# A change to a kernel

A Trainium2 kernel in raw Bass. Each change is traced through the code before it is run; then its result is given, and at the end why.

## The inputs

From the reference program:

~~~python
D_MODEL = 1024
BATCH = 1
SEQ = 256
DEPTH = 2
HEAD_DIM = 64
ROPE_DIM = HEAD_DIM // 4
ROPE_THETA = 500000.0
NORM_EPS = 1e-6
NEG_INF = -1e30
FORCE_SCORE = 1e6
NSA_HEADS = 8
NSA_KV_GROUPS = 2
NSA_HPG = NSA_HEADS // NSA_KV_GROUPS
CMP_LEN = 32
CMP_STRIDE = 16
SLC_BLOCK = 64
SLC_TOPK = 16
WINDOW = 512
FOX_HEADS = 8
Q_BLOCK = 128
SLC_SUB = 32
NSA_Q = NSA_HEADS * HEAD_DIM
NSA_KV = NSA_KV_GROUPS * HEAD_DIM
NSA_GATES = 3 * NSA_HEADS
FOX_W = FOX_HEADS * HEAD_DIM
A_SPLITS = (NSA_Q, NSA_KV, NSA_KV, NSA_KV, NSA_KV, NSA_KV, NSA_KV, NSA_GATES, FOX_W, FOX_W, FOX_W, FOX_HEADS)
IN_A_WIDTH = sum(A_SPLITS)
MIX_A_WIDTH = NSA_Q + FOX_W
GLA_HEADS = 4
GLA_DK = D_MODEL // 2
GLA_DV = D_MODEL
GLA_DK_HEAD = GLA_DK // GLA_HEADS
GLA_DV_HEAD = GLA_DV // GLA_HEADS
GLA_RANK = 16
GLA_TAU = 16.0
GLA_CHUNK = 64
C_SPLITS = (GLA_DK, GLA_DK, GLA_DV, GLA_DV, GLA_RANK)
IN_C_WIDTH = sum(C_SPLITS)
D_FF = ((8 * D_MODEL // 3 + 127) // 128) * 128
N_EXPERTS = 8
TOP_K = 2
~~~

The reference program's inputs, by name, type and shape:

~~~text
x: float32 [1, 256, 1024]
a_norm: float32 [1, 1024]
a_w_in: float32 [1, 1024, 2848]
a_q_norm: float32 [1, 64]
a_k_norm: float32 [1, 64]
a_pe_k: float32 [1, 32, 64]
a_pe_v: float32 [1, 32, 64]
a_cmp_k_w1: float32 [1, 2048, 64]
a_cmp_k_w2: float32 [1, 64, 64]
a_cmp_v_w1: float32 [1, 2048, 64]
a_cmp_v_w2: float32 [1, 64, 64]
a_gate_bias: float32 [1, 24]
a_fox_q_norm: float32 [1, 64]
a_fox_k_norm: float32 [1, 64]
a_fox_f_bias: float32 [1, 8]
a_w_out: float32 [1, 1024, 1024]
f_norm: float32 [1, 1024]
f_w_gate: float32 [1, 1024, 2816]
f_w_up: float32 [1, 1024, 2816]
f_w_down: float32 [1, 2816, 1024]
c_norm: float32 [1, 1024]
c_w_in: float32 [1, 1024, 3088]
c_w_a2: float32 [1, 16, 512]
c_b_a: float32 [1, 512]
c_o_norm: float32 [1, 256]
c_w_out: float32 [1, 1024, 1024]
m_norm: float32 [1, 1024]
m_router: float32 [1, 1024, 8]
m_w_gate: float32 [1, 8, 1024, 2816]
m_w_up: float32 [1, 8, 1024, 2816]
m_w_down: float32 [1, 8, 2816, 1024]
~~~

## The kernel

This version passes the check below. Parts that the changes do not touch are left out, as marked.

~~~python
from contextlib import ExitStack
from itertools import product
import concourse.bass as bass
import numpy as np
from concourse import mybir
F32 = mybir.dt.float32
F32R = mybir.dt.float32r
BF16 = mybir.dt.bfloat16
I32 = mybir.dt.int32
U32 = mybir.dt.uint32
ALU = mybir.AluOpType
ACT = mybir.ActivationFunctionType
AX = mybir.AxisListType
P = 128
SEQ, DM = 256, 1024
NT = SEQ // P
NK = DM // P
HD = 64
# ... lines 19 to 24 left out
CH = 256
NCH = DFF // CH
BLK = 512
UB = 4
RAW = 8
SPLIT = 4
NE = 8
# ... lines 32 to 35 left out
GH = 4
NLEV = 7
RING = 3
A_IN_CG, C_IN_CG = 6, 6
# ... lines 40 to 43 left out
U_C_IN = U_FFN + NCH * CHUNK_UNITS
U_C_OUT = U_C_IN + C_IN_CG * NK // UB
U_MOE = U_C_OUT + 2 * NK // UB
# ... lines 47 to 52 left out
C_ID, C_TRI, C_ONES, C_IOTA, C_LEV = 0, 128, 256, 384, 512
# ... lines 54 to 58 left out
C_REP = C_HMASK + 8
C_FOLD = C_REP + 2 * P
C_TOK = C_FOLD + NE
C_END = C_TOK + NT
R_QN, R_KN, R_FQ, R_FK, R_ON, R_GB, R_FB, R_EPS = 0, 64, 128, 129, 256, 258, 282, 130
R_NORM = 290
R_BA = R_NORM + 4 * NK
R_ROUTER = R_BA + GH
R_A1 = R_ROUTER + NK * NE
R_PE = R_A1 + NK * 16
R_END = R_PE + 2 * 16
# ... lines 70 to 110 left out
def trunk(nc, x_d, w_d, const_d, mask_d, small_d, comp_d, wa2_d, row_d, out_d):
    ctx = ExitStack()
    with ctx:
# ... lines 114 to 126 left out
        sw = sb("sw", [P, 384], F32R)
        cst = sb("cst", [P, C_END])
        msk_bits = sb("msk_bits", [P, 512 + P], mybir.dt.uint16)
        msk = msk_bits[:, :].bitcast(BF16)
        sml = sb("sml", [P, R_END])
        wa2 = sb("wa2", [32, 512])
        ss = sb("ss", [P, NT])
        rstd = sb("rstd", [P, NT])
# ... lines 135 to 138 left out
        mxi = sb("mxi", [P, 2, 8], U32)
# ... lines 140 to 143 left out
        class Carve:
            def __init__(self):
                self.at = 0
            def __call__(self, n, dt=F32):
                a = arena[:, self.at:self.at + n]
# ... lines 149 to 158 stand in the diff
        iota = cst[:, C_IOTA:C_IOTA + P]
        mident = msk[:, 512:512 + P]
        bank = [ctx.enter_context(nc.psum_tensor(f"bank{i}", [P, 512], F32)) for i in range(8)]
        c0 = Carve()
        front = c0(A_IN_CG * NT * BLK)
        proj4 = front.rearrange("p (c t n) -> p c t n", c=A_IN_CG, t=NT)
        proj = [proj4[:, i, :, :] for i in (5, 0, 2, 3, 4, 1)]
        qT = c0(4 * SEQ).rearrange("p (r n) -> p r n", r=4)
        keyT = c0(2 * SEQ).rearrange("p (b n) -> p b n", b=2)
# ... lines 168 to 232 left out
        hact = sb("hact", [P, 2, CH])
        h2_hi = sb("h2_hi", [P, 2, CH], F32R)
        h2_lo = sb("h2_lo", [P, 2, CH], F32R)
        picks = sb("picks", [P, 4, DM])
        hng = sb("hng", [P, NT, DM])
        y_hi = sb("y_hi", [P, DM], F32R)
# ... lines 239 to 244 stand in the diff
        tokens_d = nc.dram_tensor("tokens", (SEQ, DM), F32, kind="Internal").ap()
        sums_d = nc.dram_tensor("sums", (Y_NONE + 1, DM), F32, kind="Internal").ap()
        norm_row, zero_row = picks[:, 3, :], picks[0:1, 2, :]
        at_rank = picks[:, 0, 0:4 * P].rearrange("p (i n) -> p i n", i=4)
# ... lines 249 to 254 left out
        lg = cf(16).rearrange("p (t n) -> p t n", t=2)
        mx = cf(16).rearrange("p (t n) -> p t n", t=2)
        idf = cf(16).rearrange("p (t n) -> p t n", t=2)
        ee = cf(2)
        w12 = cf(4).rearrange("p (t n) -> p t n", t=2)
        oh = cf(2 * 16).rearrange("p (w t n) -> p w t n", w=2, t=2)
        gate = cf(24).rearrange("p (t n) -> p t n", t=2)
        slot = cf(24).rearrange("p (t n) -> p t n", t=2)
        picked = cf(16).rearrange("p (t n) -> p t n", t=2)
        cur = cf(4).rearrange("p (w t) -> p w t", w=2)
# ... lines 265 to 269 left out
        which, pos, rank_of, fits, kept, w_kept = (cf(4) for _ in range(6))
        sums_at = cf(4).bitcast(I32)
        ids = cf(2 * 16).rearrange("p (w t n) -> p w t n", w=2, t=2)
        slot_token = cf(NE).bitcast(I32)
        token_id = cst[:, C_TOK:C_TOK + NT]
        NAMES = """x_in x_in1 ident_in gain_in small_in block_in0 block_in1 block_in2 pair_in block_hi block_lo const_in tile0 half_rows late_in w_hi w_lo units_used x_ready ss rstd root_diag roots_psum roots
            hT_psum hT_hi hT sw_hi sw_lo
            dve_chain act_chain pool_chain
            y_hi xg_hi h2_hi m_h2_hi proj kc_psum kc blk hid hid_in tanh gelu cmp2
            cmp2_sb kcmp_ss kcmp_sqrt kcmp kcmpT_psum kcmpT vrep vbd squares head_ss head_sqrt head_done gate_z
# ... lines 280 to 288 stand in the diff
            return sum(NT * NK if j in GAINED else NT * 2 for j in range(g))
        def gain_col(g, k):
            return R_ON + k % 2 if g == 4 else R_NORM + NK * GAINED[g] + k
        def turned_at(g, t, k):
# ... lines 293 to 295 left out
        def in_psum(g, t, half):
            return 4 * g + (2 * half + t if g in HALF_MAJOR else 2 * t + half) + 1
# ... lines 298 to 326 left out
        def _(sp):
# ... lines 328 to 332 left out
            sp.dma_start(cst[:, C_ID:C_ID + P], const_d[:, C_ID:C_ID + P]).then_inc(S["ident_in"], 16)
            sp.dma_start(sml[:, R_NORM:R_NORM + 4 * NK], small_d[:, R_NORM:R_NORM + 4 * NK]).then_inc(S["gain_in"], 16)
# ... lines 335 to 342 left out
            for c in (slice(0, R_NORM), slice(R_NORM + 4 * NK, R_END)):
                sp.dma_start(sml[:, c], small_d[:, c]).then_inc(S["small_in"], 16)
            fetch(3)
            sp.dma_start(cst[:, C_ID + P:C_END], const_d[:, C_ID + P:C_END]).then_inc(S["const_in"], 16)
# ... lines 347 to 368 left out
            sp.wait_ge(S["route"], 1)
# ... lines 370 to 379 left out
            for i, (half, t) in enumerate(product(range(2), range(NT))):
                c = slice(half * BLK, (half + 1) * BLK)
                sp.wait_ge(S["x_ready"], n_over * 4 + (X_MOE + 5 + i))
# ... lines 383 to 385 left out
        def _(pool):
            chain = [0]
            def link(ins):
                chain[0] += 1
                ins.then_inc(S["pool_chain"], 1)
                pool.wait_ge(S["pool_chain"], chain[0])
            def inv_root(out, in_, width, n, done):
                r = in_.shape[0]
                link(nc.gpsimd.tensor_scalar(in_, in_, 1.0 / width, EPS, ALU.mult, ALU.add))
                nc.gpsimd.tensor_tensor(out, in_, mhalf[0:r, 0:n], ALU.pow).then_inc(S[done], 1)
            link(nc.gpsimd.memset(mhalf[:], -0.5))
            def norm(n):
                pool.wait_ge(S["ss"], NT * (n + 1))
                inv_root(rstd[:], ss[:], DM, NT, "rstd")
# ... lines 400 to 402 left out
            norm(2)
            for t in range(NT):
                pool.wait_ge(S["gla_ss"], GH * (t + 1))
                inv_root(ors[:, t * GH:(t + 1) * GH], oss[:, t * GH:(t + 1) * GH], 256, GH, "gla_rstd")
# ... lines 407 to 413 stand in the diff
            pool.wait_ge(S["zeroed"], 1)
            nc.gpsimd.dma_start(sums_d[Y_NONE:Y_NONE + 1, :], zero_row).then_inc(S["zero_out"], 16)
            pool.wait_ge(S["zero_out"], 16)
            pool.wait_ge(S["tokens_out"], 16 * NT)
            pool.wait_ge(S["slot_token"], 1)
            def fetch_rows(n):
                pool.wait_ge(S["xg_psum"], 2 * (n - 1))
                nc.gpsimd.indirect_dma_start(hn[:, n % 2, :], None, tokens_d[:, :],
                                             bass.IndirectOffsetOnAxis(slot_token[:, n:n + 1], 0))\
                  .then_inc(S[("rows_even", "rows_odd")[n % 2]], 16)
            fetch_rows(1)
            fetch_rows(2)
            for e in range(NE - 1):
                pool.wait_ge(S["y_out"], 2 * (e + 1))
                nc.gpsimd.dma_start(sums_d[0:Y_NONE, :].rearrange("(p e) d -> e p d", e=NE - 1)[e], ybuf[:, :]).then_inc(S["y_stored"], 16)
                if e + 3 < NE:
                    fetch_rows(e + 3)
            pool.wait_ge(S["sums_at"], 1)
            pool.wait_ge(S["y_stored"], 16 * (NE - 1))
            for i in range(4):
                nc.gpsimd.indirect_dma_start(picks[:, i, :], None, sums_d[:, :],
                                             bass.IndirectOffsetOnAxis(sums_at[:, i:i + 1], 0))\
                  .then_inc(S["picks_in"], 16)
        @block.tensor
        def _(pe):
            mm = nc.tensor.matmul
# ... lines 440 to 443 left out
            def transposes(src, g, t, ready, halves=(0, 1)):
                for half in halves:
                    ready(half)
                    for j in range(4):
                        k = half * 4 + j
                        last = nc.tensor.transpose(bank[TURN_BANKS[g][t][half]][:, j * P:(j + 1) * P],
                                                   src[:, t, k * P:(k + 1) * P], ident)
                    last.then_inc(S["hT_psum"], 1)
# ... lines 452 to 454 left out
            def keep_busy(n, b):
                for _ in range(n):
                    mm(bank[b][:, :], mident, msk[:, 0:512], start=True, stop=True)
            def small_products(g, parts, dst):
                for k in range(NK):
                    turned_k(g, 1, k)
                    w = parts[:, k, :, :].rearrange("p w n -> p (w n)")
                    mm(dst, w, hT_hi[:, k, :], start=(k == 0), stop=False)
                    last = mm(dst, w, hT_lo[:, k, :], start=False, stop=(k == NK - 1))
                return last
# ... lines 465 to 481 left out
            def by_tile(u0, cg, banks, turn=None, hook_at=None, hook=None):
                for t in range(NT):
                    for k in range(NK):
                        b = cg * NK + k
                        if (t, k) == hook_at:
                            hook()
                        if turn is not None:
                            turned_k(turn, t, k)
                        if t == 0 and u0 == U_A_IN and cg == 0:
                            if b % UB == UB - 1:
                                pe.wait_ge(S["w_lo"], b // UB + 1)
                            else:
                                pe.wait_ge(S["block_lo"], 3 * (b // UB) + b % UB + 1)
                        elif t == 0 and b % UB == 0:
                            pe.wait_ge(S["w_lo"], u0 + b // UB + 1)
                        w_h, w_l = block_at(u0, b)
                        last = mm3(bank[banks[t]][:, :], hT_hi[:, k, t * P:(t + 1) * P],
                                   hT_lo[:, k, t * P:(t + 1) * P], w_h, w_l, k == 0, k == NK - 1)
                        if t == NT - 1 and b % UB == UB - 1:
                            last.then_inc(S["units_used"], 1)
                    if t == 0:
                        last.then_inc(S["tile0"], 1)
# ... lines 504 to 600 left out
            def qk_pair(u):
# ... lines 602 to 609 left out
                for j in range(n):
                    for g in range(NG):
                        h, rows = h0 + 4 * g + j, slice(g * HD, (g + 1) * HD)
# ... lines 613 to 650 left out
            for t in range(NT):
                mm(bank[4 + t][:, :], pcT[:, t, :], vbd, start=True, stop=True).then_inc(S["cmp_o"], 1)
# ... lines 653 to 663 left out
            by_tile(U_A_OUT, 1, A_OUT_BANKS[1], None, (1, 2),
                    lambda: transposes(x, 2, 0, lambda half: pe.wait_ge(S["x_ready"], 1 + 2 * half)))
            def gate_up(i, half):
# ... lines 667 to 670 left out
                if half == 0 and i >= 2:
                    pe.wait_ge(S["hact"], i - 1)
# ... lines 673 to 681 left out
            def hidden_T(i):
                pe.wait_ge(S["hact"], i + 1)
# ... lines 684 to 688 left out
            def down(i):
# ... lines 690 to 701 left out
                elif c == NCH - 1:
                    last.then_inc(S["first_rows"], 1)
            n = len(steps)
            for i in range(n):
                gate_up(i, 0)
                if i == 0:
                    transposes(x, 2, 1, lambda half: pe.wait_ge(S["x_ready"], 2 + 2 * half))
# ... lines 709 to 715 left out
            def rows_turned(t, half):
                transposes(x, 3, t, lambda half: pe.wait_ge(S["x_ready"], 4 + 2 * t + half + 1), (half,))
            u = U_FFN + dense_d(NCH - 1)
            pe.wait_ge(S["h2T"], n)
            for half in range(2):
                for j in range(2):
                    last = mm3(bank[6 + half][:, :], h2_hi[:, (n - 1) % 2, j * P:(j + 1) * P],
                               h2_lo[:, (n - 1) % 2, j * P:(j + 1) * P], *block_at(u, 2 * j + half), False, j == 1)
                    if (half, j) == (0, 1):
                        last.then_inc(S["half_rows"], 1)
                        rows_turned(0, 0)
                    if (half, j) == (1, 0):
                        rows_turned(1, 0)
            last.then_inc(S["units_used"], 1)
# ... lines 730 to 736 stand in the diff
                for t in range(NT):
                    last = mm(bank[7][:, t * P:(t + 1) * P], ones, root_diag[:, t * P:(t + 1) * P], start=True, stop=True)
                last.then_inc(S["roots_psum"], 1)
            def decays():
                pe.wait_ge(S["a1_sb"], 1)
                for h in range(GH):
                    last = mm(bank[4 + h // 2][:, h % 2 * SEQ:(h % 2 + 1) * SEQ], wa2[:, h * P:(h + 1) * P],
# ... lines 744 to 835 left out
            pe.wait_ge(S["lev_taken"], NLEV + 2)
            mix_values(0)
            mix_values(1)
            by_tile(U_C_IN, 5, (2, 3), None, (1, 4),
# ... lines 840 to 858 stand in the diff
            mm(bank[2][:, 0:8], ones, picked[:, 0, :], start=True, stop=False)
            mm(bank[2][:, 0:8], ones, picked[:, 1, :], start=False, stop=True).then_inc(S["count"], 1)
            def dispatch(k):
                pe.wait_ge(S["hng"], NT)
                pe.wait_ge(S["disp"], k + 1)
                for half in range(2):
                    for j in range(4):
                        c = slice((half * 4 + j) * P, (half * 4 + j + 1) * P)
                        for t in range(NT):
                            last = mm(bank[(3, 7)[half]][:, j * P:(j + 1) * P], hng[:, t, c], disp[:, t, :],
# ... lines 869 to 884 left out
            def expert(e, base, par, fresh=False, drain=False, second=False):
                def split_unit(pos):
                    pe.wait_ge(S["w_lo"], e * EXP_UNITS + (U_MOE + pos + 1))
# ... lines 888 to 904 left out
                def m_down(c):
                    w = split_unit(pos_d(c, drain))
                    pe.wait_ge(S["m_h2T"], e * NCH + (c + 1))
                    if c == 0 and not fresh:
                        pe.wait_ge(S["y_out"], e * 2)
                    first, final = c in (0,), c % NCH == NCH - 1
                    for a in range(2):
                        for b in range(2):
                            j, half = (b, a) if c == NCH - 1 else (a, b)
                            last = mm3(bank[4 + half][:, :], h2_hi[:, (par + c) % 2, j * P:(j + 1) * P],
                                       h2_lo[:, (par + c) % 2, j * P:(j + 1) * P], *w(2 * j + half),
                                       first and j == 0, final and j == 1)
                        if c == NCH - 1 and a == 0:
# ... lines 918 to 923 stand in the diff
                        pe.wait_ge(S["m_hact"], e * NCH + (c - 1))
                    for half in range(2):
                        if c == 0:
                            pe.wait_ge(S["xg"], e * 2 + half + 1)
# ... lines 928 to 930 left out
                    if fresh and not drain and c == 3:
                        pe.wait_ge(S["ranks"], 1)
                        for i, (w, t) in enumerate(product(range(2), range(NT))):
                            last = mm(bank[6][:, 0:NE], at_rank[:, i, :], ids[:, w, t, :], start=(i == 0), stop=(i == 3))
                        last.then_inc(S["table"], 1)
                    if drain and c == TURN:
                        pe.wait_ge(S["disp"], e - NE + 3)
                        pe.wait_ge(S["cur"], (e - NE + 2) * 2 + 2)
# ... lines 939 to 944 left out
                    if not drain and c in (GATHER + 1, GATHER + 2):
                        half = c - GATHER - 1
                        pe.wait_ge(S[("rows_even", "rows_odd")[(e + 1) % 2]], 16 * ((e + 2) // 2))
# ... lines 948 to 958 left out
            for e in range(NE):
                expert(e, U_MOE + e * EXP_UNITS, e % 2, fresh=(e == 0), drain=(e == NE - 1))
# ... lines 961 to 965 left out
        def _(act):
            A = nc.scalar.activation
            def norm(n, t):
                if n == 0:
                    act.wait_ge(S[("x_in", "x_in1")[t]], 16)
                elif n == 2:
                    act.wait_ge(S["x_ready"], 4 + 2 * (t + 1))
                else:
                    act.wait_ge(S["x_ready"], (0, 0, 0, 8)[n] + 3 + t)
                A(hn[:, t, :], x[:, t, :], ACT.Square, accum_out=ss[:, t:t + 1]).then_inc(S["ss"], 1)
            def split(u):
                act.wait_ge(s_loaded[u % RAW], 16 * (u // RAW + 1))
                if u >= SPLIT:
                    act.wait_ge(S["units_used"], u - SPLIT + 1)
                nc.scalar.copy(whi[:, u % SPLIT, :, :], raw[:, u % RAW, :, :]).then_inc(S["w_hi"], 1)
            def turned(g, t, halves=(0, 1)):
                cols = slice(t * P, (t + 1) * P)
                for half in halves:
                    src = bank[TURN_BANKS[g][t][half]]
                    act.wait_ge(S["hT_psum"], in_psum(g, t, half))
                    if g not in GAINED:
                        nc.scalar.copy(hT_hi[:, half * 4:half * 4 + 4, cols],
                                       src[:, :].rearrange("p (k n) -> p k n", k=4)).then_inc(S["hT_hi"], 1)
                        continue
                    for j in range(4):
                        k = half * 4 + j
                        gc = gain_col(g, k)
                        A(hT_hi[:, k, cols], src[:, j * P:(j + 1) * P], ACT.Copy, scale=sml[:, gc:gc + 1])\
                          .then_inc(S["hT_hi"], 1)
# ... lines 995 to 997 left out
            def split_block(u, b):
# ... lines 999 to 1004 left out
                nc.scalar.copy(whi[:, u, b, :], raw[:, u, b, :]).then_inc(S["w_hi" if b == UB - 1 else "block_hi"], 1)
# ... lines 1006 to 1017 left out
            for parts, src in small_weights:
                nc.scalar.copy(parts[:, :, 0, :], src).then_inc(S["sw_hi"], 1)
            act.wait_ge(S["rstd"], 1)
            def head_squares(cg, which, first):
                n = BLK - first
                for t in range(NT):
                    A(sq[:, sq_at[which] + t * n:sq_at[which] + (t + 1) * n], bank[4 + 2 * (cg % 2) + t][:, first:BLK],
                      ACT.Square, scale=rstd[:, t:t + 1]).then_inc(S["squares"], 1)
# ... lines 1026 to 1033 left out
            def fox_copied(i):
                w, t, half = i // 4, i // 2 % 2, i % 2
                act.wait_ge(S["foxT_psum"], i + 1)
                A((fqT, fkT)[w][0:66, half * 4:half * 4 + 4, t * P:(t + 1) * P],
                  bank[i % 4][0:66, :].rearrange("p (h n) -> p h n", h=4), ACT.Copy,
                  scale=sml[0:66, (R_FQ, R_FK)[w]:(R_FQ, R_FK)[w] + 1]).then_inc(S["foxT"], 1)
            for cg in range(A_IN_CG):
# ... lines 1041 to 1043 left out
                if cg == A_IN_CG - 1:
# ... lines 1045 to 1047 left out
                    A(sc, sc, ACT.Exp, scale=HD ** -0.5).then_inc(S["cmp_e"], 1)
# ... lines 1049 to 1078 left out
                if cg == 2:
# ... lines 1080 to 1086 left out
                    A(fz[:, 3, :], fz[:, 2, :], ACT.Ln, bias=1.0).then_inc(S["fox_l"], 1)
            for u in range(AU):
# ... lines 1089 to 1093 left out
                for j in range(n):
                    last = A(pbuf[:, u % 2, j * kw:(j + 1) * kw], score_bank(u)[:, j * kw:(j + 1) * kw], ACT.Exp,
                             scale=HD ** -0.5, bias=negm[:, seq_of(u), h0 + j:h0 + j + 1],
# ... lines 1097 to 1108 left out
            act.wait_ge(S["rstd"], 2)
            n_steps = len(steps)
            for i, (c, t) in enumerate(steps):
# ... lines 1112 to 1117 left out
                A(sg[:, i % 2, :], bank[i % 2][:, 0:CH], ACT.Silu, scale=rstd[:, t:t + 1]).then_inc(S["silu"], 1)
                if t and c < NCH - 1:
                    split(freed + 3)
                if i >= 1:
                    act.wait_ge(S["h2T_psum"], i)
                    nc.scalar.copy(h2_hi[:, (i - 1) % 2, :], bank[2][:, 0:CH]).then_inc(S["h2_hi"], 1)
# ... lines 1124 to 1127 left out
            nc.scalar.copy(h2_hi[:, (n_steps - 1) % 2, :], bank[2][:, 0:CH]).then_inc(S["h2_hi"], 1)
# ... lines 1129 to 1136 left out
            nc.scalar.copy(roots, bank[7][:, 0:SEQ]).then_inc(S["roots"], 1)
            split(U_C_IN + 3)
            act.wait_ge(S["z"], 1)
            for h in range(GH):
                A(gz.rearrange("p (t h n) -> p t h n", t=NT, h=GH)[:, :, h, :],
                  bank[4 + h // 2][:, h % 2 * SEQ:(h % 2 + 1) * SEQ].rearrange("p (t n) -> p t n", t=NT),
                  ACT.Identity, bias=sml[:, R_BA + h:R_BA + h + 1]).then_inc(S["zb"], 1)
            act.wait_ge(S["zb"], GH)
            A(ge, gz, ACT.Abs).then_inc(S["absz"], 1)
            act.wait_ge(S["absz"], 1)
            A(ge, ge, ACT.Exp, scale=-1.0).then_inc(S["act_chain"], 1)
            act.wait_ge(S["act_chain"], 2)
            A(ge, ge, ACT.Ln, bias=1.0).then_inc(S["soft"], 1)
            split(U_C_IN + 4)
            act.wait_ge(S["logd"], 1)
            A(ga, gz, ACT.Exp, scale=1.0 / 16.0).then_inc(S["decay"], 1)
            split(U_C_IN + 5)
            split(U_C_IN + 6)
            def vr(cg, only=None):
                half = cg % 2
                for t in range(NT) if only is None else (only,):
                    if cg == 5 and t == 0:
                        act.wait_ge(S["tile0"], 4)
# ... lines 1160 to 1163 left out
                    A(dst, b[:, :], ACT.Copy if cg < 4 else ACT.Silu, scale=rstd[:, t:t + 1]).then_inc(S["gla_vr"], 1)
            def level_copy(l):
# ... lines 1166 to 1171 left out
                nc.scalar.copy(block_of(level_k(l), l - 1, 1), block_of(level_k(l - 1), l - 1, 1))                  .then_inc(S["lev_copy"], 1)
            def far_copy():
# ... lines 1174 to 1177 left out
                nc.scalar.copy(block_of(kfar, NLEV - 1, 1), block_of(level_k(NLEV - 1)[:, 0:512], NLEV - 1, 1))                  .then_inc(S["lev_copy"], 1)
# ... lines 1179 to 1203 left out
            nc.scalar.copy(far, bank[LEVEL_BANKS[NLEV]][:, :]).then_inc(S["far_sb"], 1)
# ... lines 1205 to 1207 left out
            vr(5, 0)
            turned(4, 0)
            split(U_C_IN + 13)
            vr(5, 1)
            turned(4, 1)
# ... lines 1213 to 1226 stand in the diff
            def fetched(n, par, half):
                act.wait_ge(S["xg_psum"], n * 2 + half + 1)
                nc.scalar.copy(hT_hi[:, half * 4:half * 4 + 4, par * P:(par + 1) * P],
                               bank[(3, 7)[half]][:, :].rearrange("p (k n) -> p k n", k=4)).then_inc(S["xg_hi"], 1)
            def store_sums(e):
                act.wait_ge(S["units_used"], U_MOE + (e + 1) * EXP_UNITS)
                if e:
                    act.wait_ge(S["y_stored"], 16 * e)
                for half in range(2):
                    nc.scalar.copy(ybuf[:, half * BLK:(half + 1) * BLK], bank[4 + half][:, :]).then_inc(S["y_out"], 1)
            def final_sums(kth, used):
                for half in range(2):
                    if half == 0:
                        act.wait_ge(S["first_half"], kth + 1)
# ... lines 1241 to 1244 left out
            def expert(e, base, par, loads, fresh=False, drain=False, second=False):
                def split_unit(pos):
# ... lines 1247 to 1252 left out
                    nc.scalar.copy(whi[:, u % SPLIT, :, :], raw[:, u % RAW, :, :]).then_inc(S["w_hi"], 1)
                def hidden_turned(c):
                    act.wait_ge(S["m_h2T_psum"], e * NCH + (c + 1))
                    nc.scalar.copy(h2_hi[:, (par + c) % 2, :], bank[2][:, 0:CH]).then_inc(S["m_h2_hi"], 1)
# ... lines 1257 to 1261 left out
                for c in range(NCH):
# ... lines 1263 to 1265 left out
                    act.wait_ge(S["units_used"], e * EXP_UNITS + (U_MOE + pos_g(c, 1, fresh) + 1))
                    A(sg[:, (par + c) % 2, :], bank[(par + c) % 2][:, 0:CH], ACT.Silu).then_inc(S["m_silu"], 1)
# ... lines 1268 to 1270 left out
                    if drain and c == TURN:
                        act.wait_ge(S["combT_psum"], e - NE + 2)
                        nc.scalar.copy(gslot[:, :], bank[6][:, 2 * P:2 * P + 1])
                        nc.scalar.copy(combT[:, :, :], bank[6][:, 0:2 * P].rearrange("p (t n) -> p t n", t=NT))\
# ... lines 1275 to 1277 left out
                    if c >= 2 or not fresh:
                        split_unit(pos_d(c - 2, drain) + SPLIT)
                if drain:
                    hidden_turned(NCH - 1)
# ... lines 1282 to 1287 stand in the diff
            act.wait_ge(S["route"], 1)
            n_over = act.value_load(ovi[0:1, 0:1], min_val=0, max_val=OVER_ROUNDS)
            with act.Fori(NE, NE + OVER_ROUNDS) as e:
                with act.If(n_over > e - NE):
                    expert(e, U_END, 0, lambda pos: loads_over(e, pos), fresh=True, drain=True, second=True)
        @block.vector
        def _(dve):
            V = nc.vector
            chain = [0]
            def link(ins):
                chain[0] += 1
                ins.then_inc(S["dve_chain"], 1)
                dve.wait_ge(S["dve_chain"], chain[0])
            def bc(ap, axis, n):
                a = ap.unsqueeze(axis)
                shape = list(a.shape)
                shape[axis] = n
                return a.to_broadcast(shape)
            def split(u):
                dve.wait_ge(S["w_hi"], u + 1)
                V.tensor_tensor(low[:, u % RAW, :, :], raw[:, u % RAW, :, :], whi[:, u % SPLIT, :, :].bitcast(F32),
                                ALU.subtract).then_inc(S["w_lo"], 1)
            def turned(g, t, halves=(0, 1)):
                cols = slice(t * P, (t + 1) * P)
                for half in halves:
                    src = bank[TURN_BANKS[g][t][half]]
                    if g not in GAINED:
                        at = (slice(None), slice(half * 4, half * 4 + 4), cols)
                        dve.wait_ge(S["hT_hi"], turned_at(g, t, half * 4))
                        V.tensor_tensor(hT_lo[at], src[:, :].rearrange("p (k n) -> p k n", k=4),
                                        hT_hi[at].bitcast(F32), ALU.subtract).then_inc(S["hT"], 1)
                        continue
                    dve.wait_ge(S["hT_hi"], turned_at(g, t, half * 4 + 3))
                    for j in range(4):
                        k = half * 4 + j
                        gc = gain_col(g, k)
                        V.scalar_tensor_tensor(hT_lo[:, k, cols], src[:, j * P:(j + 1) * P], sml[:, gc:gc + 1],
                                               hT_hi[:, k, cols].bitcast(F32), ALU.mult, ALU.subtract)\
                         .then_inc(S["hT"], 1)
            def residual(u0, cg, t, banks, tiles):
                if t == 0:
                    dve.wait_ge(S["tile0"], tiles)
# ... lines 1330 to 1332 left out
                V.tensor_tensor(xs, xs, bank[banks[cg][t]][:, :], ALU.add).then_inc(S["x_ready"], 1)
            def head_sums(nh, which):
# ... lines 1335 to 1337 left out
                V.tensor_reduce(hss[:, which, 0:n], s3, AX.X, ALU.add).then_inc(S["head_ss"], 1)
# ... lines 1339 to 1377 left out
            turned(0, 1)
# ... lines 1379 to 1383 left out
            dve.wait_ge(S["const_in"], 16)
            dve.wait_ge(S["small_in"], 32)
            tab = cst[:, C_ROPE:C_ROPE + 64].rearrange("p (t n) -> p t n", t=NT)
            head_roots(4, 0)
# ... lines 1388 to 1394 stand in the diff
            for v in range(2):
                dve.wait_ge(S["kc_psum"], v + 1)
                src = bank[v][0:HD, :].rearrange("p (g n) -> p g n", g=NG)
                V.tensor_copy(kc2[0:HD, v, :, :], src).then_inc(S["kc"], 1)
                V.tensor_copy(kc2[HD:P, v, :, 0:SEQ - 1], src[:, :, 1:SEQ]).then_inc(S["kc"], 1)
            dve.wait_ge(S["kc"], 4)
            for v in range(2):
                for g in range(NG):
                    first = kc2[:, v, g, :].rearrange("p (m j w) -> p j m w", j=8, w=2)[:, :, :, 0]
                    pe_ = sml[:, R_PE + 16 * v:R_PE + 16 * (v + 1)]
                    V.tensor_tensor(blkT[:, v, 0:8, g, :], first[:, :, 0:NCMP], bc(pe_[:, 0:8], 2, NCMP), ALU.add)
                    V.tensor_tensor(blkT[:, v, 8:16, g, :], first[:, :, 1:NCMP + 1], bc(pe_[:, 8:16], 2, NCMP),
                                    ALU.add).then_inc(S["blk"], 1)
# ... lines 1408 to 1410 left out
            V.tensor_tensor(gat.rearrange("p (t n) -> p t n", t=NT), proj[1][:, :, 256:280],
                            bc(sml[:, R_GB:R_GB + 24], 1, NT), ALU.add).then_inc(S["gate_z"], 1)
# ... lines 1413 to 1450 left out
            V.tensor_reduce(hss[0:30, 4, 0:1], kcm[0:30, 1, :], AX.X, ALU.add).then_inc(S["kcmp_ss"], 1)
# ... lines 1452 to 1476 left out
            V.tensor_tensor(vbd.rearrange("p (h d) -> p h d", h=NH), bc(bank[2][:, 0:HD], 1, NH),
                            bc(cst[:, C_HMASK:C_HMASK + 8], 2, HD), ALU.mult).then_inc(S["vbd"], 1)
# ... lines 1479 to 1500 left out
            V.tensor_tensor(s15, s15, bc(m3, 3, NCMP), ALU.subtract).then_inc(S["cmp_d"], 1)
            dve.wait_ge(S["cmp_e"], 1)
            link(V.tensor_reduce(sumc.rearrange("p (t h) -> p t h", t=NT), s15, AX.X, ALU.add))
            V.tensor_tensor(s16, s16, bc(cm01, 2, NH), ALU.mult).then_inc(S["cmp_p"], 1)
# ... lines 1505 to 1587 left out
            def dense_sum(t, half):
                xs = x[:, t, half * BLK:(half + 1) * BLK]
                V.tensor_tensor(xs, xs, bank[4 + 2 * t + half][:, :], ALU.add).then_inc(S["x_ready"], 1)
            dve.wait_ge(S["first_rows"], 1)
# ... lines 1592 to 1602 left out
            dve.wait_ge(S["rstd"], 3)
            V.tensor_scalar(root_diag[:, 0:P], ident, rstd[:, 0:1], None, ALU.mult)
            V.tensor_scalar(root_diag[:, P:SEQ], ident, rstd[:, 1:2], None, ALU.mult).then_inc(S["root_diag"], 1)
# ... lines 1606 to 1608 left out
            V.tensor_tensor(a1T[0:32, :], bank[6][0:32, 0:SEQ], roots[0:32, :], ALU.mult).then_inc(S["a1_sb"], 1)
# ... lines 1610 to 1621 left out
            V.scalar_tensor_tensor(gz, gz, 0.0, ge, ALU.min, ALU.subtract).then_inc(S["logd"], 1)
# ... lines 1623 to 1652 left out
            def take_same():
                for t in range(NT):
                    dve.wait_ge(S["lev_psum"], t + 1)
                    V.tensor_tensor(att[:, t, :].rearrange("p (h n) -> p h n", h=GH),
                                    bank[4 + t][:, :].rearrange("p (h n) -> p h n", h=GH), bc(ident, 1, GH), ALU.mult)                     .then_inc(S["lev_taken"], 1)
            def take(l):
# ... lines 1659 to 1667 left out
                V.copy_predicated(dst, bc(mask, 1, NT * GH), src).then_inc(S["lev_taken"], 1)
            def mixed(t, heads_):
                dve.wait_ge(S["gla_rstd"], t + 1)
                for h in heads_:
# ... lines 1672 to 1674 left out
                    V.scalar_tensor_tensor(gm[:, t, h * 256:(h + 1) * 256], b[:, i % 2 * 256:(i % 2 + 1) * 256],
                                           ors[:, i:i + 1], gr[:, t, h * 256:(h + 1) * 256], ALU.mult, ALU.mult)                     .then_inc(S["mixed"], 1)
# ... lines 1677 to 1699 left out
            mixed(0, (0, 1))
            mixed(0, (2, 3))
            turned(4, 0)
            mixed(1, (0, 1))
            split(U_C_IN + 13)
            mixed(1, (2, 3))
            turned(4, 1)
            split(U_C_OUT + 2)
            residual(U_C_OUT, 0, 0, C_OUT_BANKS, 5)
# ... lines 1709 to 1739 stand in the diff
                link(V.reciprocal(w12[:, :, 0], w12[:, :, 0]))
                link(V.tensor_tensor(w12[:, :, 1], w12[:, :, 0], ee, ALU.mult))
                link(V.memset(gate[:, :, :], 0.0))
                for t in range(NT):
# ... lines 1744 to 1752 stand in the diff
                R = OVER_ROUNDS
                link(V.tensor_tensor_scan(over[:, 1, :], ones[:, 0:8], over[:, 0, :], 0.0, ALU.mult, ALU.add))
                V.tensor_copy(ovf[:, 0:1], over[:, 1, 7:8])
                link(V.tensor_tensor(osel, bc(over[:, 1, :], 1, R), bc(iota[:, 1:R + 1], 2, NE), ALU.is_equal))
                link(V.tensor_tensor(osel, osel, bc(over[:, 0, :], 1, R), ALU.mult))
                for col in (slot, gate):
                    link(V.tensor_tensor(ovt, bc(col[:, :, 0:NE], 2, R), bc(osel, 1, NT), ALU.mult))
                    link(V.tensor_reduce(col[:, :, NE:NE + R], ovt, AX.X, ALU.add))
                link(V.tensor_scalar(slot[:, :, NE:NE + R], slot[:, :, NE:NE + R], -float(CAP), None, ALU.add))
                link(V.tensor_tensor(osel, osel, bc(iota[:, 0:NE], 1, R), ALU.mult))
                link(V.tensor_reduce(ovf[:, 1:1 + R], osel, AX.X, ALU.add))
                V.tensor_copy(ovi[:, :], ovf[0:1, :]).then_inc(S["route"], 1)
# ... lines 1765 to 1772 stand in the diff
            def four(a_):
                return a_.rearrange("p (w t) -> p w t", w=2)
            def ranks():
                link(V.tensor_tensor(spot, oh, bc(slot[:, :, 0:NE], 1, 2), ALU.mult))
                link(V.tensor_reduce(four(rank_of), spot, AX.X, ALU.add))
                for i in range(4):
                    V.tensor_scalar(at_rank[:, i, :], iota, rank_of[:, i:i + 1], None, ALU.is_equal)
                V.tensor_tensor(ids, oh, bc(bc(token_id, 1, 2), 3, NE), ALU.mult).then_inc(S["ranks"], 1)
            def positions():
                link(V.tensor_tensor(spot, oh, bc(bc(iota[:, 0:NE], 1, NT), 1, 2), ALU.mult))
                link(V.tensor_reduce(four(which), spot, AX.X, ALU.add))
                link(V.scalar_tensor_tensor(pos, rank_of, float(NE - 1), which, ALU.mult, ALU.add))
# ... lines 1785 to 1787 left out
                V.tensor_scalar(sums_at, pos, float(Y_NONE), None, ALU.add).then_inc(S["sums_at"], 1)
                link(V.tensor_tensor(four(w_kept), four(kept), w12.rearrange("p t w -> p w t"), ALU.mult))
            def combine(w, t):
                i = 2 * w + t
                dve.wait_ge(S["picks_in"], 64)
                dve.wait_ge(S["x_ready"], X_MOE + i)
                V.scalar_tensor_tensor(x[:, t, :], picks[:, i, :], w_kept[:, i:i + 1], x[:, t, :], ALU.mult, ALU.add)\
                 .then_inc(S["x_ready"], 1)
            def fetched_lower(n, par, half):
                at = (slice(None), slice(half * 4, half * 4 + 4), slice(par * P, (par + 1) * P))
                dve.wait_ge(S["xg_hi"], n * 2 + half + 1)
                V.tensor_tensor(hT_lo[at], bank[(3, 7)[half]][:, :].rearrange("p (k n) -> p k n", k=4),
                                hT_hi[at].bitcast(F32), ALU.subtract).then_inc(S["xg"], 1)
            def sums_lower(kth):
                for half in range(2):
                    dve.wait_ge(S["y_hi"], kth * 2 + half + 1)
                    ys = slice(half * BLK, (half + 1) * BLK)
                    V.scalar_tensor_tensor(y_lo[:, ys], bank[4 + half][:, :], gslot[:, 0:1], y_hi[:, ys].bitcast(F32),
                                           ALU.mult, ALU.subtract).then_inc(S["ysb"], 1)
            def scattered(kth):
                for i in range(4):
# ... lines 1809 to 1811 left out
                    V.tensor_tensor(xs, xs, bank[DRAIN_BANKS[i]][:, :], ALU.add).then_inc(S["x_ready"], 1)
            def expert(e, base, par, fresh=False, drain=False, second=False):
                def split_unit(pos):
# ... lines 1815 to 1817 left out
                    dve.wait_ge(S["w_hi"], e * EXP_UNITS + (U_MOE + pos + 1))
                    V.tensor_tensor(low[:, u % RAW, :, :], raw[:, u % RAW, :, :],
                                    whi[:, u % SPLIT, :, :].bitcast(F32), ALU.subtract).then_inc(S["w_lo"], 1)
                def hidden_lower(c):
                    dve.wait_ge(S["m_h2_hi"], e * NCH + (c + 1))
                    V.tensor_tensor(h2_lo[:, (par + c) % 2, :], bank[2][:, 0:CH],
                                    h2_hi[:, (par + c) % 2, :].bitcast(F32), ALU.subtract).then_inc(S["m_h2T"], 1)
# ... lines 1825 to 1830 left out
                for c in range(NCH):
# ... lines 1832 to 1838 left out
                    if fresh and not drain:
                        if c == 2:
                            ranks()
                        if c == 4:
                            dve.wait_ge(S["table"], 1)
                            V.tensor_copy(slot_token, bank[6][:, 0:NE]).then_inc(S["slot_token"], 1)
# ... lines 1845 to 1864 left out
            dve.wait_ge(S["count"], 1)
# ... lines 1866 to 1868 left out
            for e in range(NE):
                expert(e, U_MOE + e * EXP_UNITS, e % 2, fresh=(e == 0), drain=(e == NE - 1))
            dve.wait_ge(S["route"], 1)
# ... lines 1872 to 1875 left out
def pack_blocks(w):
    rows, cols = w.shape
# ... lines 1878 to 1894 left out
def layout(inp):
# ... lines 1896 to 1937 left out
    return {"x": a(inp["x"])[0], "weights": stream, "constants": constants(), "masks": masks(), "small": small,
            "compress": comp, "w_a2": np.tile(a(inp["c_w_a2"])[0], (2, 1)),
            "norm_row": np.tile(a(inp["m_norm"])[0], (P, 1))}
# ... lines 1941 to 1943 left out
TURN_BANKS = {0: ((0, 1), (2, 3)), 1: ((6, 7), (2, 3)), 2: ((2, 3), (4, 5)), 3: ((0, 4), (3, 5)),
              4: ((0, 1), (2, 3)), 5: ((0, 1), (2, 3))}
A_OUT_BANKS, C_OUT_BANKS = ((4, 5), (6, 7)), ((6, 4), (7, 5))
# ... lines 1947 to 1962 left out
~~~

## The check

Each version is built for the chip and then run in the instruction-level simulator with its race detector on. The run must end, and the outputs must be finite and agree with the reference within bounds. A version can fail by a data race, a semaphore race, a deadlock, NaN or inf, wrong values, a read of memory that it has not written, or a refusal by the build. The simulator fills memory that was never written with NaN and refuses most reads of bytes that still belong to an earlier tile.

## Change 1, to the kernel above

~~~diff
--- before.py
+++ after.py
@@ -149,10 +149,9 @@
                 self.at += n
                 assert self.at <= ARENA, self.at
                 return a
-        sw_router = sw[:, 0:128].rearrange("p (k w n) -> p k w n", k=NK, w=2)
+        router = sml[:, R_ROUTER:R_ROUTER + NK * NE].rearrange("p (k n) -> p k n", k=NK)
         sw_a1 = sw[:, 128:384].rearrange("p (k w n) -> p k w n", k=NK, w=2)
-        small_weights = [(sw_router, sml[:, R_ROUTER:R_ROUTER + NK * NE].rearrange("p (k n) -> p k n", k=NK)),
-                         (sw_a1, sml[:, R_A1:R_A1 + NK * 16].rearrange("p (k n) -> p k n", k=NK))]
+        small_weights = [(sw_a1, sml[:, R_A1:R_A1 + NK * 16].rearrange("p (k n) -> p k n", k=NK))]
         ident = cst[:, C_ID:C_ID + P]
         tri = cst[:, C_TRI:C_TRI + P]
         ones = cst[:, C_ONES:C_ONES + P]
@@ -239,6 +238,7 @@
         y_lo = sb("y_lo", [P, DM], F32R)
         disp = sb("disp", [P, NT, P])
         combT = sb("combT", [P, NT, P], F32R)
+        rows_T = [picks[:, t, :].rearrange("p (k n) -> p k n", k=NK) for t in range(NT)]
         gslot = sb("gslot", [P, 1])
         ybuf = sb("ybuf", [P, DM])
         mtab = sb("mtab", [P, 600])
@@ -280,9 +280,9 @@
             gate_e fox_z fox_l fox_lf cum aug headT_psum headT foxT_psum foxT foxT_late cmp_s cmp_d cmp_e cmp_p
             cmp_pT_psum cmp_pT cmp_o scores rowmax probs probsT_psum probsT pv o_done gu silu hact h2T_psum
             h2T a1 a1_sb z zb absz soft logd decay gla_qk gla_vr lev lev_copy lev_psum lev_taken far_sb gla_o gla_ss
-            gla_rstd mixed first_rows logitsT_psum logitsT logits gap gap_exp picked rank count route disp
+            gla_rstd mixed first_rows router rows_T logits gap gap_exp picked rank count route disp
             combT_psum combT xg_psum xg cur m_silu m_hact m_h2T_psum m_h2T ysb scat out
-            norm_row zeroed zero_out hng tokens_out ranks table slot_token rows_even rows_odd y_out y_stored sums_at picks_in first_half""".split()
+            norm_row zeroed zero_out hng rows tokens_out ranks table slot_token rows_even rows_odd y_out y_stored sums_at picks_in first_half""".split()
         S = {n: sem(n) for n in NAMES}
         s_loaded = [sem(f"loaded{i}") for i in range(RAW)]
         def turned_before(g):
@@ -407,7 +407,7 @@
             pool.wait_ge(S["mixed"], NT * GH)
             nc.gpsimd.dma_start(norm_row, row_d[:, :]).then_inc(S["norm_row"], 16)
             norm(3)
-            pool.wait_ge(S["hng"], NT)
+            pool.wait_ge(S["rows"], NT)
             for t in range(NT):
                 nc.gpsimd.dma_start(tokens_d[t * P:(t + 1) * P, :], hng[:, t, :]).then_inc(S["tokens_out"], 16)
             nc.gpsimd.memset(zero_row, 0.0).then_inc(S["zeroed"], 1)
@@ -730,7 +730,7 @@
             rows_turned(0, 1)
             rows_turned(1, 1)
             def low_rank():
-                pe.wait_ge(S["sw_lo"], 2)
+                pe.wait_ge(S["sw_lo"], 1)
                 small_products(3, sw_a1, bank[6][0:32, 0:SEQ]).then_inc(S["a1"], 1)
             def spread_roots():
                 pe.wait_ge(S["root_diag"], 1)
@@ -840,19 +840,25 @@
                     lambda: transposes(gm, 4, 0, lambda half: pe.wait_ge(S["mixed"], 2 * (half + 1))))
             by_tile(U_C_OUT, 0, C_OUT_BANKS[0], 4, (0, 4),
                     lambda: transposes(gm, 4, 1, lambda half: pe.wait_ge(S["mixed"], GH + 2 * (half + 1))))
-            by_tile(U_C_OUT, 1, C_OUT_BANKS[1], None, (1, 2),
-                    lambda: transposes(x, 5, 0, lambda half: pe.wait_ge(S["x_ready"], 8 + 1 + 2 * half)))
-            transposes(x, 5, 1, lambda half: pe.wait_ge(S["x_ready"], 8 + 2 + 2 * half))
-            keep_busy(3, 5)
-            small_products(5, sw_router, bank[4][0:16, 0:SEQ]).then_inc(S["logitsT_psum"], 1)
-            keep_busy(3, 5)
-            pe.wait_ge(S["logitsT"], 1)
-            for t in range(NT):
-                last = mm(bank[4][:, SEQ + t * 8:SEQ + t * 8 + 8], hact[0:16, 0, t * P:(t + 1) * P],
-                          cst[0:16, C_FOLD:C_FOLD + NE], start=True, stop=True)
-            last.then_inc(S["logits"], 1)
-            keep_busy(12, 5)
-            pe.wait_ge(S["picked"], 1)
+            def early_rows():
+                transposes(x, 5, 0, lambda half: pe.wait_ge(S["x_ready"], 8 + 1 + 2 * half))
+                transposes(x, 5, 1, lambda half: pe.wait_ge(S["x_ready"], 8 + 2), (0,))
+            def logits(t, half):
+                pe.wait_ge(S["rows_T"], 2 * t + half + 1)
+                for k in range(4 * half, 4 * half + 4):
+                    last = mm(bank[4 + 2 * t][:, 0:NE], rows_T[t][:, k, :], router[:, k, :],
+                              start=(k == 0), stop=(k == NK - 1))
+                if half:
+                    last.then_inc(S["logits"], 1)
+            by_tile(U_C_OUT, 1, C_OUT_BANKS[1], None, (1, 2), early_rows)
+            pe.wait_ge(S["router"], 1)
+            logits(0, 0)
+            transposes(x, 5, 1, lambda half: pe.wait_ge(S["x_ready"], 8 + 4), (1,))
+            logits(0, 1)
+            logits(1, 0)
+            logits(1, 1)
+            keep_busy(5, 5)
+            pe.wait_ge(S["picked"], 2)
             mm(bank[1][:, 0:8], tri, picked[:, 0, :], start=True, stop=True)
             mm(bank[1][:, 8:16], ones, picked[:, 0, :], start=True, stop=False)
             mm(bank[1][:, 8:16], tri, picked[:, 1, :], start=False, stop=True).then_inc(S["rank"], 1)
@@ -918,6 +924,7 @@
                             last.then_inc(S["first_half"], 1)
                     last.then_inc(S["units_used"], 1)
                 if second:
+                    pe.wait_ge(S["rows"], NT)
                     dispatch(e - NE + 2)
                 for c in range(NCH):
                     if c >= 2 or not fresh:
@@ -1213,14 +1220,19 @@
             split(U_C_OUT + 2)
             split(U_C_OUT + 3)
             split(U_MOE)
-            turned(5, 0)
+            split(U_MOE + 1)
+            def rows_turned(t, half):
+                act.wait_ge(S["hT_psum"], in_psum(5, t, half))
+                nc.scalar.copy(rows_T[t][:, half * 4:half * 4 + 4, :],
+                               bank[TURN_BANKS[5][t][half]][:, :].rearrange("p (k n) -> p k n", k=4))\
+                  .then_inc(S["rows_T"], 1)
+            rows_turned(0, 0)
+            rows_turned(0, 1)
+            rows_turned(1, 0)
             norm(3, 0)
-            split(U_MOE + 1)
-            turned(5, 1)
+            split(U_MOE + 2)
+            rows_turned(1, 1)
             norm(3, 1)
-            act.wait_ge(S["logitsT_psum"], 1)
-            nc.scalar.copy(hact[0:16, 0, :], bank[4][0:16, 0:SEQ]).then_inc(S["logitsT"], 1)
-            split(U_MOE + 2)
             split(U_MOE + 3)
             act.wait_ge(S["gap"], 1)
             A(ee, ee, ACT.Exp).then_inc(S["gap_exp"], 1)
@@ -1282,6 +1294,9 @@
                     final_sums(e - NE + 1, (e + 1) * EXP_UNITS + U_MOE)
             for half in range(2):
                 fetched(0, 0, half)
+            act.wait_ge(S["rstd"], 4)
+            for t in range(NT):
+                A(hng[:, t, :], hng[:, t, :], ACT.Copy, scale=rstd[:, t:t + 1]).then_inc(S["rows"], 1)
             for e in range(NE):
                 first = U_MOE + e * EXP_UNITS
                 expert(e, first, e % 2, lambda pos: 16 * ((first + pos) // RAW + 1), fresh=(e == 0), drain=(e == NE - 1))
@@ -1388,7 +1403,8 @@
             link(head_scale(keys, 4, 0, R_KN, keys))
             rope(keys, tab, 4, four(rA, 4), four(rB, 4)).then_inc(S["head_done"], 1)
             split(5)
-            dve.wait_ge(S["sw_hi"], 2)
+            dve.wait_ge(S["sw_hi"], 1)
+            V.tensor_tensor(router, router, bc(sml[:, R_NORM + 3 * NK:R_NORM + 4 * NK], 2, NE), ALU.mult).then_inc(S["router"], 1)
             for parts, src in small_weights:
                 V.tensor_tensor(parts[:, :, 1, :], src, parts[:, :, 0, :].bitcast(F32), ALU.subtract)\
                  .then_inc(S["sw_lo"], 1)
@@ -1709,31 +1725,30 @@
             split(U_C_OUT + 3)
             residual(U_C_OUT, 0, 1, C_OUT_BANKS, 5)
             split(U_MOE)
+            split(U_MOE + 1)
             residual(U_C_OUT, 1, 0, C_OUT_BANKS, 6)
-            turned(5, 0)
+            def weighted(t):
+                dve.wait_ge(S["x_ready"], 8 + 3 + t)
+                V.tensor_tensor(hng[:, t, :], x[:, t, :], norm_row, ALU.mult).then_inc(S["hng"], 1)
+            dve.wait_ge(S["norm_row"], 16)
+            weighted(0)
             residual(U_C_OUT, 1, 1, C_OUT_BANKS, 6)
-            split(U_MOE + 1)
-            turned(5, 1)
-            dve.wait_ge(S["rstd"], 4)
-            def normed(t):
-                V.scalar_tensor_tensor(hng[:, t, :], x[:, t, :], rstd[:, t:t + 1], norm_row, ALU.mult, ALU.mult)\
-                 .then_inc(S["hng"], 1)
-            dve.wait_ge(S["norm_row"], 16)
-            normed(0)
-            dve.wait_ge(S["logits"], 1)
-            for t in range(NT):
-                link(V.tensor_scalar(lg[:, t, :], bank[4][:, SEQ + 8 * t:SEQ + 8 * t + 8], rstd[:, t:t + 1], None,
-                                     ALU.mult))
-            for t in range(NT):
+            weighted(1)
+            link(V.memset(slot[:, :, :], -1.0))
+            def chosen(t):
+                dve.wait_ge(S["logits"], t + 1)
+                link(V.tensor_copy(lg[:, t, :], bank[4 + 2 * t][:, 0:NE]))
                 link(V.max(mx[:, t, :], lg[:, t, :]))
                 link(V.max_index(mxi[:, t, :], mx[:, t, :], lg[:, t, :]))
-            link(V.tensor_copy(idf, mxi[:, :, :]))
-            V.tensor_tensor(ee, mx[:, :, 1], mx[:, :, 0], ALU.subtract).then_inc(S["gap"], 1)
-            for t in range(NT):
-                for w in range(2):
-                    V.tensor_scalar(oh[:, w, t, :], iota[:, 0:8], idf[:, t, w:w + 1], None, ALU.is_equal)
-            link(V.memset(slot[:, :, :], -1.0))
-            V.tensor_tensor(picked, oh[:, 0, :, :], oh[:, 1, :, :], ALU.add).then_inc(S["picked"], 1)
+                link(V.tensor_copy(idf[:, t, :], mxi[:, t, :]))
+                V.tensor_scalar(oh[:, 0, t, :], iota[:, 0:8], idf[:, t, 0:1], None, ALU.is_equal)
+                link(V.tensor_scalar(oh[:, 1, t, :], iota[:, 0:8], idf[:, t, 1:2], None, ALU.is_equal))
+                V.tensor_tensor(picked[:, t, :], oh[:, 0, t, :], oh[:, 1, t, :], ALU.add).then_inc(S["picked"], 1)
+            chosen(0)
+            chosen(1)
+            link(V.tensor_tensor(ee, mx[:, :, 1], mx[:, :, 0], ALU.subtract))
+            dve.wait_ge(S["rstd"], 4)
+            V.tensor_tensor(ee, ee, rstd[:, :], ALU.mult).then_inc(S["gap"], 1)
             def gates():
                 dve.wait_ge(S["gap_exp"], 1)
                 link(V.tensor_scalar(w12[:, :, 0], ee, 1.0, None, ALU.add))
@@ -1744,9 +1759,8 @@
                     link(V.tensor_scalar(gate[:, t, 0:8], oh[:, 0, t, :], w12[:, t, 0:1], None, ALU.mult))
                     link(V.scalar_tensor_tensor(gate[:, t, 0:8], oh[:, 1, t, :], w12[:, t, 1:2], gate[:, t, 0:8],
                                                 ALU.mult, ALU.add))
-            normed(1)
             dve.wait_ge(S["rank"], 1)
-            dve.wait_ge(S["picked"], 1)
+            dve.wait_ge(S["picked"], 2)
             link(V.tensor_tensor(slot[:, :, 0:8], bank[1][:, 0:16].rearrange("p (t n) -> p t n", t=NT), picked, ALU.mult))
             link(V.tensor_scalar(slot[:, :, 0:8], slot[:, :, 0:8], -1.0, None, ALU.add))
             def overflow():
@@ -1765,8 +1779,13 @@
             def prepare(col, k, before_gates=None):
                 V.tensor_copy(cur[:, 0, :].unsqueeze(2), slot[:, :, bass.ds(col, 1)]).then_inc(S["cur"], 1)
                 dve.wait_ge(S["cur"], k * 2 + 1)
-                V.tensor_scalar(disp[:, 0, :], iota, cur[:, 0, 0:1], None, ALU.is_equal)
-                V.tensor_scalar(disp[:, 1, :], iota, cur[:, 0, 1:2], None, ALU.is_equal).then_inc(S["disp"], 1)
+                for t in range(NT):
+                    if before_gates is None:
+                        last = V.tensor_scalar(disp[:, t, :], iota, cur[:, 0, t:t + 1], None, ALU.is_equal)
+                    else:
+                        last = V.tensor_scalar(disp[:, t, :], iota, cur[:, 0, t:t + 1], rstd[:, t:t + 1],
+                                               ALU.is_equal, ALU.mult)
+                last.then_inc(S["disp"], 1)
                 if before_gates is not None:
                     before_gates()
                 V.tensor_copy(cur[:, 1, :].unsqueeze(2), gate[:, :, bass.ds(col, 1)]).then_inc(S["cur"], 1)
~~~

### Trace

1. Hunks in order.
 - Declarations: `sw_router` goes. `router` is a view of `sml`, and `small_weights` has one entry.
 - `rows_T` views `picks[:, 0]` and `picks[:, 1]`.
 - Semaphores: `logitsT_psum` and `logitsT` go; `router`, `rows_T` and `rows` come.
 - Pool: the token store waits `rows` in place of `hng`.
 - PE: `sw_lo` is waited at 1. Router products become `logits(t, half)` into banks 4 and 6, `picked` is waited at 2, and the overflow dispatch waits `rows`.
 - ACT: `turned(5, ...)` becomes copies into `rows_T`, the splits move, and `hng` is scaled in place after `fetched(0, ...)`.
 - DVE: `router` is scaled by the gain, `weighted` replaces `normed`, `chosen(t)` works per tile, the gap is multiplied by `rstd`, and `prepare` may multiply by `rstd`.

2. Router weights. DVE has waited `small_in` 32 before the new multiply, which covers both small DMAs. The gain columns 3*NK..4*NK arrive in the single `gain_in` DMA; DVE's earlier `turned(0, ...)` reads gains from that DMA behind `hT_hi`, so the data is ordered through ACT, though ACT's own wait on `gain_in` is left out. Shapes: `router` is [P, 8, 8], and the gain is broadcast from [P, 8] along axis 2. In-place elementwise fp32 with all starts at partition 0 is legal. ACT no longer copies this range. `sw_hi` and `sw_lo` now reach 1, and their printed waits ask 1. PE waits `router` 1.

3. Do the `rows_T` bytes collide with other users of `picks`? `norm_row` is index 3 and `zero_row` is index 2, so the pool DMA and memset miss indices 0 and 1. `at_rank` is index 0, written by `ranks()` in expert 0 at c == 2. DVE has by then waited `logits` 2, which PE raises after its last read of `rows_T`. The final gathers into `picks` follow `sums_at`, later on DVE. No overlap in time.

4. Transpose counts for g = 5. PE emits (0,0), (0,1), (1,0) in `early_rows`, then (1,1), giving `hT_psum` 21, 22, 23, 24. ACT waits `in_psum(5,t,half)` = 20 + 2t + half + 1 unless 5 is in HALF_MAJOR. That set is left out, but the old order for g = 5 was also t-major and used the same formula. `rows_T` rises 1..4 in the order PE waits for it, 2t + half + 1.

5. Can the hook deadlock? It runs in cg 1 at t = 1, k = 2 and waits `x_ready` 9, 11, then 10. Value 11 comes from `residual(U_C_OUT, 1, 0, ...)`, which needs `tile0` 6, raised at the end of t = 0 and so already past. DVE first does `split(U_MOE + 1)`, which needs ACT's copy; that needs `units_used` U_C_OUT + 2, raised at the end of cg 0. ACT runs this split before `rows_turned(0, 0)`. ACT's later `split(U_MOE + 2)` needs U_C_OUT + 3, raised at t = 1, k = 3, right after the hook. The (1,1) transpose needs `x_ready` 12 from DVE, which in between waits only `norm_row` and its own count 11, apart from `residual`'s own wait at t = 1 for the end of cg 1, which PE has passed before that transpose. No cycle. Unit order on ACT stays consecutive, so the `w_hi` values keep their meaning.

6. PSUM banks. `C_OUT_BANKS` puts cg 0 in banks 6 and 4 and cg 1 in 7 and 5. Bank 6 is freed at `x_ready` 9 and bank 4 at 10; PE has waited both in `early_rows` before any logits. Bank 5 is freed at 12, waited before (1,1) and hence before `keep_busy(5, 5)`. The g = 5 banks 0..3 last held g = 4 transposes; cg 0's `turned_k` over both tiles precedes cg 1. The rank products use bank 1 and the counts bank 2: PE has waited `rows_T` 4, so ACT has read them. Logits go to separate banks per tile, with `start` only at k = 0. The transpose between halves goes to bank 3, so, as the Trainium skill's PSUM page has it, `first_mm` clears only its own bank and quadrants and the open sum in bank 4 survives.

7. Logit reads: `logits` becomes 1 after tile 0 and 2 after tile 1. `chosen(0)` reads bank 4 while PE may write bank 6, a different bank. The expert's reuse of bank 4 comes after PE waits `picked` 2, past both DVE copies.

8. Is `picked` sound on DVE? The `oh[:, 0]` write has no wait of its own; the second write is linked directly behind it, so the chain wait is met only after an instruction issued later has completed on a strict FIFO queue. ScalarE, VectorE and GpSimdE queues are strict FIFO per the skill's PSUM page. That page speaks of the queue, not of completion in so many words; still, one intervening operation also stands between the first write and the reader, which the VectorE page measures as enough. `idf`, `mx`, `lg` and `slot` are linked. `picked` is fenced by its own semaphore at 2 before DVE reads it.

9. Values. Logits are x times gain-scaled router, without `rstd`; a positive per-token factor leaves the top two unchanged. The gap (mx1 - mx0) is multiplied by `rstd` after `rstd` 4, before Exp. Correct. ACT waits `gap` only after both `norm(3, t)` calls, so the pool can reach `rstd` 4.

10. Does normalization reach every use of `hng`? `weighted` writes x times `norm_row`, waiting `norm_row` 16 and its own `x_ready` 11 or 12. The first dispatch multiplies by `disp`, scaled by `rstd` when `before_gates` is given. The call is left out, but `gates` is defined for the first prepare. Both pointer scalars are fp32, so they share a dtype, as the VectorE page requires of two in one instruction. Later prepares pass None and give 0/1, which suits combining and overflow dispatch from scaled rows.

11. Could ACT scale `hng` while dispatch 0 still reads it? ACT first runs `fetched(0, 0, 1)`, waiting `xg_psum` 2, raised after the second half's last product; TensorE matmuls complete in order. DVE's write reached PE by `hng` 2 and so ACT transitively. `rstd` 4 is waited. `ACT.Copy` with a pointer scale is already used in `turned`. The pool stores tokens after `rows` 2, and overflow dispatch waits the same. Is there a cycle? Dispatch 0 needs nothing the pool produces after `norm(3)`, so the pool waiting there is harmless.

12. Removed waits: `turned(5, ...)` gave `hT_hi` and `hT` increments used only by g = 5. `fetched` writes `hT_hi` after `xg_psum`, which is after cg 1's reads by PE order. `hact` loses its routing use. The early `slot` memset follows `residual(U_C_OUT, 1, 1, ...)`, past the C-layer products; where `cf` lies is left out.

13. Weighing: no fault is met. The riskiest new access is ACT's in-place scaling of `hng`, closed by `act.wait_ge(S["xg_psum"], n * 2 + half + 1)` at value 2, with `pool.wait_ge(S["rows"], NT)` behind it. Residual doubt lies in the unseen `prepare` calls and the `cf` layout. The forecast is a pass.

Verdict before the run: it passes the check (chance of passing: 84 in 100).

### Result

The version passed the check. It also gave the right result on a Trainium2 chip.

## Why change 1 passed

A near version failed with a data race:

~~~text
RaceCondition: Single-core race (core 0)
READ(x) without proper synchronization with prior op WRITE(x) which is DVE instruction #422, but this READ is only synchronized with DVE instructions through #418.
Prior Instruction I-11148 : DVE TensorTensor wait:S[tile0]>=6 out=[dt.float32@x_set+512:[[2048, 128], [1, 512]]] in=[dt.float32@x_set+512:[[2048, 128], [1, 512]], dt.float32@bank7_set:[[512, 128], [1, 512]]] op=AluOpType.add  update:S[x_ready]++1
[cut]
~~~

From that version to this one:

~~~diff
--- before.py
+++ after.py
@@ -847,5 +847,5 @@
                 pe.wait_ge(S["rows_T"], 2 * t + half + 1)
                 for k in range(4 * half, 4 * half + 4):
-                    last = mm(bank[4][:, SEQ + 8 * t:SEQ + 8 * t + 8], rows_T[t][:, k, :], router[:, k, :],
+                    last = mm(bank[4 + 2 * t][:, 0:NE], rows_T[t][:, k, :], router[:, k, :],
                               start=(k == 0), stop=(k == NK - 1))
                 if half:
@@ -1729,4 +1729,5 @@
             residual(U_C_OUT, 1, 0, C_OUT_BANKS, 6)
             def weighted(t):
+                dve.wait_ge(S["x_ready"], 8 + 3 + t)
                 V.tensor_tensor(hng[:, t, :], x[:, t, :], norm_row, ALU.mult).then_inc(S["hng"], 1)
             dve.wait_ge(S["norm_row"], 16)
@@ -1737,5 +1738,5 @@
             def chosen(t):
                 dve.wait_ge(S["logits"], t + 1)
-                link(V.tensor_copy(lg[:, t, :], bank[4][:, SEQ + 8 * t:SEQ + 8 * t + 8]))
+                link(V.tensor_copy(lg[:, t, :], bank[4 + 2 * t][:, 0:NE]))
                 link(V.max(mx[:, t, :], lg[:, t, :]))
                 link(V.max_index(mxi[:, t, :], mx[:, t, :], lg[:, t, :]))
~~~

The easiest place to break is `weighted(t)`, which reads `x[:, t, :]` just after `residual(U_C_OUT, 1, t, ...)` has written that tile's second half, both on DVE. The line that keeps it right is `dve.wait_ge(S["x_ready"], 8 + 3 + t)`. The four C-output residuals raise `x_ready` to 9, 10, 11 and 12, so the tiles wait for 11 and 12.

The near version lacks that line. The message names the prior write: a DVE add into `x_set+512` from bank 7 after `tile0` >= 6. That is `residual(U_C_OUT, 1, 0, ...)`. The part shown does not name the reader. The only line of the repair that orders a read of `x` stands in `weighted`, directly before its read, so the reader is `weighted(0)`, whose only wait in the near version, on `norm_row`, concerns the pool's DMA and not this add. The near version also keeps both tiles' logits in bank 4, where `chosen(0)` could read while PE writes those of tile 1; the repair moves tile 1 to bank 6, but the message, which is about `x`, does not report that.

The deciding rule is that same-engine order does not make a read-after-write safe. It is in the message (synchronized only "through #418", the write being "#422") and in the Trainium skill's VectorE page, which measured a stale tail on trn2 when no semaphore stood between two such operations.

The kernel before the change was protected by `dve.wait_ge(S["rstd"], 4)` ahead of `normed`: ACT's `norm(3, t)` waits `x_ready` 11 and 12 before feeding it. The near version on a chip: not run.

The trace in hindsight. The forecast was right. Step 10 decided it: it names `weighted` waiting "its own `x_ready` 11 or 12", and 8 + 3 + t gives 11 and 12. It does not explain why a same-engine wait is needed, nor that the old `rstd` wait gave this order.

Step 5's "in between waits only `norm_row` and its own count 11" rests on left-out lines, because the waits of `residual` at t = 1 are not printed. Steps 2 (`gain_in` on ACT), 10 (the `prepare` call), 11 (where `xg_psum` is raised) and 12 (the `cf` layout) also lean on unseen lines.

The pass shows no harm from those on the tested runs; the correct chip result adds one run without proving every order.

To carry over. When a change moves a Vector read of a tile up to directly behind the Vector write of that tile, and drops a wait that ordered them through other engines, check that the read waits on the write's own semaphore at the recounted value.
